# A change to a kernel

A Trainium2 kernel in Tile. Each change is traced through the code before it is run; then its result is given, and at the end why.

## The inputs

From the reference program:

~~~python
D_MODEL = 1024
BATCH = 1
SEQ = 256
DEPTH = 2
HEAD_DIM = 64
EPS = 1e-6
SWA_Q_HEADS = 8
SWA_KV_HEADS = 2
SWA_GROUP = SWA_Q_HEADS // SWA_KV_HEADS
WINDOW = 128
BLOCK = 128
SWA_WIDTH = SWA_Q_HEADS * HEAD_DIM
KV_WIDTH = SWA_KV_HEADS * HEAD_DIM
SSM_WIDTH = D_MODEL // 2
SSM_GROUP_CH = 16
SSM_GROUPS = SSM_WIDTH // SSM_GROUP_CH
SSM_STATE = 64
DT_MIN = 0.001
DT_MAX = 0.1
EVEN_IN = SWA_WIDTH + 2 * KV_WIDTH + SSM_WIDTH
EVEN_MIX = SWA_WIDTH + SSM_WIDTH
SB_HEADS = D_MODEL // HEAD_DIM
SB_WIDTH = SB_HEADS * HEAD_DIM
SB_BLOCK = 128
D_FF = -(-8 * D_MODEL // (3 * 256)) * 256
N_EVEN = (DEPTH + 1) // 2
N_ODD = DEPTH // 2
DEPTH_2 = 1
M_HEADS = 4
M_HEAD_DIM = 128
M_WIDTH = M_HEADS * M_HEAD_DIM
CONV_W = 4
CHUNK = 128
A_HEADS = 8
A_HEAD_DIM = 64
A_WIDTH = A_HEADS * A_HEAD_DIM
DIL_PATTERNS = ((128, 1), (512, 4), (2048, 16))
N_BUCKETS = 32
MAX_DISTANCE = 2048
MIX_WIDTH = M_WIDTH + A_WIDTH
IN_COLS = 3 * M_WIDTH + 2 * M_HEADS + 3 * A_WIDTH
PEER_HEADS = 8
def setup_inputs(seed=0):
    out = dict(first_inputs(seed))
    for name, value in second_inputs(seed + 1).items():
        if name != "x":
            out[name + "_2"] = value
    return out
def setup_inputs(seed=0):
    import zlib
    import numpy as np
    out = dict(_drawn_inputs(seed))
    spreads = {}
    factors = {'even_norm': 7.186,
     'q_norm': 8.0,
     'k_norm': 8.0,
     'sinks': 4.777,
     'ssm_a_re': 8.0,
     'ssm_b_re': 3.072,
     'ssm_b_im': 3.118,
     'ssm_c_re': 3.052,
     'ssm_c_im': 3.043,
     'ssm_b_glu': 8.0,
     'odd_norm': 4.078,
     'norm1_g_2': 4.67,
     'conv_b_2': 6.433,
     'ig_b_2': 200.0,
     'mh_norm_g_2': 8.0,
     'skip_m_2': 8.0,
     'qn_g_2': 8.0,
     'kn_g_2': 8.0,
     'norm2_g_2': 8.0,
     'w_query_2': 5.814,
     'sub_keys1_2': 5.986,
     'sub_keys2_2': 5.9,
     'expert_u_2': 6.449,
     'expert_v_2': 5.792}
    for name, (base, spread) in spreads.items():
        noise = np.random.default_rng([zlib.crc32(name.encode()), seed]).standard_normal(out[name].shape)
        drawn = base * np.exp(spread * noise) if base else spread * noise
        out[name] = __import__('jax').numpy.asarray(drawn.astype(out[name].dtype))
    for name, factor in factors.items():
        out[name] = (out[name] * factor).astype(out[name].dtype)
    return out
~~~

## The kernel

This version passes the check below. Parts that the changes do not touch are left out, as marked.

~~~python
import math
from contextlib import ExitStack
import numpy as np
import concourse.bass as bass
import concourse.tile as tile
from concourse import mybir
from concourse._compat import with_exitstack
F32 = mybir.dt.float32
F32R = mybir.dt.float32r
BF16 = mybir.dt.bfloat16
I32 = mybir.dt.int32
U32 = mybir.dt.uint32
AF = mybir.ActivationFunctionType
OP = mybir.AluOpType
AX = mybir.AxisListType
PSUM = bass.MemoryType.PSUM
DRAM = bass.MemoryType.DRAM
NEG = -1.0e30
# ... lines 19 to 40 left out
LC = 4
GAINS = ("even_norm", "ffn0", "odd_norm", "ffn1", "norm1", "norm2")
# ... lines 43 to 45 left out
def tile_kernel(ctx: ExitStack, tc: tile.TileContext, x, w, eu, ev, pp, cst, rows, ifb, wif, bias, wqk, subk, out, stage=99, dbg=None):
# ... lines 47 to 49 left out
    V = nc.vector
    G = nc.gpsimd
    T = nc.tensor
    S = nc.sync
    def act(o, i, f, **k):
        return A.activation(o, i, f, **k)
    def cp(o, i):
        return A.activation(o, i, AF.Copy)
    def tt(o, a, b, op, e=None):
        return (e or V).tensor_tensor(o, a, b, op=op)
    def mul(o, a, b, e=None):
        return tt(o, a, b, OP.mult, e)
    def add(o, a, b, e=None):
        return tt(o, a, b, OP.add, e)
    def sub(o, a, b, e=None):
        return tt(o, a, b, OP.subtract, e)
    def ts(o, a, s1, s2, op0, op1=None, e=None):
        if op1 is None:
            return (e or V).tensor_scalar(o, a, s1, None, op0=op0)
        return (e or V).tensor_scalar(o, a, s1, s2, op0=op0, op1=op1)
    def stt(o, a, s, b, op0, op1, **k):
        return V.scalar_tensor_tensor(o, a, s, b, op0=op0, op1=op1, **k)
    consts = ctx.enter_context(tc.tile_pool(name="consts", bufs=1))
    acts = ctx.enter_context(tc.tile_pool(name="acts", bufs=1))
    ring = ctx.enter_context(tc.tile_pool(name="ring", bufs=1))
    dram = ctx.enter_context(tc.tile_pool(name="dram", bufs=1, space=DRAM))
    psum = ctx.enter_context(tc.tile_pool(name="psum", bufs=1, space=PSUM))
    def bank(name="mm", bufs=4):
        return psum.tile([128, 512], F32, name=name, tag=name, bufs=bufs)
    class Stream:
# ... lines 80 to 83 left out
        def prefetch(self):
            self.ahead.append(self.load())
        def next(self):
            return self.ahead.pop(0) if self.ahead else self.load()
        def load(self):
            r = self.pool.tile([128, 1024], F32, name="raw", tag="raw", bufs=self.nraw)
            S.dma_start(r, self.ap[self.i])
            self.i += 1
            hi = ring.tile([128, 1024], F32R, name="whi", tag="whi", bufs=self.nh)
            lo = ring.tile([128, 1024], F32R, name="wlo", tag="wlo", bufs=self.nh)
# ... lines 94 to 96 left out
    def split(hi, lo, src, eng_hi="a"):
        if eng_hi == "a":
            cp(hi, src)
        else:
            V.tensor_copy(hi, src)
        sub(lo, src, hi.bitcast(F32))
# ... lines 103 to 105 left out
    wk = p1.enter_context(tc.tile_pool(name="wk", bufs=1))
# ... lines 107 to 123 left out
    ident = C("ident")
    def row_b(n, pool=None, q=None):
        a, b = RR[n]
        t = pool.tile([128, b - a], F32, name="row_" + n)
        (q or A).dma_start(t, bass.AP(tensor=rows.tensor, offset=rows.offset + a, ap=[[0, 128], [1, b - a]]))
        return t
    W = Stream(w, ring, 4, "w", 3)
# ... lines 131 to 138 left out
        V.tensor_copy(bfp(0), C("ident"))
# ... lines 140 to 142 left out
    def rsqrt(y, v, n, nm, pool=wk, e=G):
        u = pool.tile([128, n], F32, name=nm + "u", tag="rs_u%d" % n, bufs=2)
        ts(y.bitcast(I32), v.bitcast(I32), -0.5, float(0x5F3759DF), OP.mult, OP.add, e)
        for _ in range(3):
# ... lines 147 to 151 left out
    def transpose4(srcs, tag="mm"):
        p = bank(tag)
        for i, s_ in enumerate(srcs):
            T.transpose(p[:, i * 128:(i + 1) * 128], s_, ident)
        return p
    def prep(gain, acc=None):
        gi = GAINS.index(gain)
        ss = wk.tile([128, 4], F32, name="nss", tag="nss", bufs=2)
        pb = [bank() for _ in range(4)]
# ... lines 161 to 175 left out
        for j in range(2):
            for hf in range(2):
                sq = wk.tile([128, 512], F32, name="nsq", tag="nsq", bufs=1)
# ... lines 179 to 196 left out
    def mm_ws(p, hi, lo, off, kn, rh, rl, stride=128):
        seq = ((hi, rh), (lo, rh), (hi, rl))
        for a, (l, r) in enumerate(seq):
            for k in range(kn):
                T.matmul(p, l[:, off + k * stride:off + k * stride + 128], r[:, k, :],
                         start=(a == 0 and k == 0), stop=(a == 2 and k == kn - 1))
    def mm_xs(p, xhi, xlo, hi, lo, first, last):
        T.matmul(p, xhi, hi, start=first, stop=False)
        T.matmul(p, xlo, hi, start=False, stop=False)
        T.matmul(p, xhi, lo, start=False, stop=last)
    def xs_block(n=512, tag="mm"):
        ps = [bank(tag), bank(tag)]
        per = 1024 // n
        for u in range(8 // per):
            hi, lo = W.next()
# ... lines 212 to 218 left out
    def out_accum():
        return [[bank("acc", 4) for _ in range(2)] for _ in range(2)]
    def out_chunk(acc, oh, ol, first, last):
        out_chunks(acc, [(oh, ol)], first, last)
    def out_chunks(acc, os, first, last):
        ws = [W.next() for _ in os]
        for j in range(2):
            sl = slice(j * 128, (j + 1) * 128)
            for i, (oh, ol) in enumerate(os):
                hi, lo = ws[i]
                for hf in range(2):
                    c = slice(hf * 512, (hf + 1) * 512)
                    mm_xs(acc[j][hf], oh[:, sl], ol[:, sl], hi[:, c], lo[:, c], first and i == 0, last and i == len(os) - 1)
    def dump(n, ap):
        if n in dbg:
            S.dma_start(dbg[n], ap)
    def even_layer(_):
        es = ExitStack()
        sb = es.enter_context(tc.tile_pool(name="sb", bufs=1))
        at = st = sb
        ppb = st.tile([128, 1024], F32, name="ppb", tag="ppb")
        dbt = sb.tile([128, 8], F32, name="dbt")
        hmask = sb.tile([128, 2], F32, name="hmask")
        u4 = sb.tile([128, 16, 4, 64], F32, name="u4")
        G.memset(u4[:, :, 0:3, :], 0.0)
        bcd = [st.tile([128, 16, LC, 2, 16], F32, name="bcd%d" % i, tag="bcd%d" % i) for i in range(2)]
        for i in range(2):
            G.memset(bcd[i], 0.0)
        clr = sb.tile([128, 2, 16, LC, 2, 16], F32, name="clr")
        G.memset(clr, 0.0)
# ... lines 249 to 252 left out
        def exp_f32(o, x_):
# ... lines 254 to 257 left out
            ts(ni, r_, 1.0 / math.log(2.0), None, OP.mult)
            V.tensor_copy(nf, ni)
            stt(r_, nf, -0.693359375, r_, OP.mult, OP.add)
            stt(r_, nf, 0.693359375 - math.log(2.0), r_, OP.mult, OP.add)
            ts(sc_, nf, 8388608.0, 127.0 * 8388608.0, OP.mult, OP.add)
            ts(q_, r_, 1.0 / math.factorial(9), None, OP.mult)
            for i_ in range(8, 0, -1):
                stt(q_, q_, 1.0 / math.factorial(i_), r_, OP.add, OP.mult)
            stt(o, q_, 1.0, sc_.bitcast(F32), OP.add, OP.mult)
# ... lines 267 to 272 left out
        kf, rr, tmp = t16("kf"), t16("rr"), t16("tmp")
        ts(ki, ai, 1.0 / (2 * math.pi), None, OP.mult)
# ... lines 275 to 277 left out
        stt(rr, kf, -C1, ai, OP.mult, OP.add)
        stt(rr, kf, -C2, rr, OP.mult, OP.add)
        stt(rr, kf, -C3, rr, OP.mult, OP.add)
        ts(tmp, rr, math.pi, -2 * math.pi, OP.is_gt, OP.mult)
        add(rr, rr, tmp)
        ts(tmp, rr, -math.pi, 2 * math.pi, OP.is_lt, OP.mult)
        add(rr, rr, tmp)
        ts(rr, rr, 3.1415925, -3.1415925, OP.min, OP.max)
        sn, sh, cs = t16("sn"), t16("sh"), t16("cs")
        act(sn, rr, AF.Sin)
        act(sh, rr, AF.Sin, scale=0.5)
        mul(sh, sh, sh)
        ts(cs, sh, -2.0, 1.0, OP.mult, OP.add)
        def cmul(orr, oii, ar_, ai_, br_, bi_, shape, e=None):
            n_ = int(np.prod(shape[1:]))
            if e is G:
                b_ = st.tile([128, 4, 512], F32, name="cmG", tag="cmG")
                t = [b_[:, k, 0:n_] for k in range(4)]
            else:
                t = [st.tile([128, 1024], F32, name="cmV", tag="oq%d" % k)[:, 0:n_] for k in range(4)]
            if len(shape) == 3:
                t = [t_.rearrange("p (s q) -> p s q", s=shape[1]) for t_ in t]
# ... lines 300 to 304 left out
            sub(orr, t1, t2, e)
# ... lines 306 to 308 left out
        pr = st.tile([128, 16, LC + 1], F32, name="pr")
        pi = st.tile([128, 16, LC + 1], F32, name="pi")
# ... lines 311 to 314 left out
        for n in (1, 2):
            b3 = lambda t: t[:, :, n:n + 1].to_broadcast([128, 16, n])
            cmul(pr[:, :, n + 1:2 * n + 1], pi[:, :, n + 1:2 * n + 1], pr[:, :, 1:n + 1], pi[:, :, 1:n + 1],
                 b3(pr), b3(pi), [128, 16, n])
        lm1, den, wr, wi, t0, t1 = (t16(n) for n in ("lm1", "den", "wr", "wi", "t0", "t1"))
# ... lines 320 to 322 left out
        mul(t1, a_im, a_im)
        add(den, t0, t1)
        V.reciprocal(den, den)
        mul(t0, lm1, a_re)
        mul(t1, lim, a_im)
        add(t0, t0, t1)
        mul(wr, t0, den)
        t2, t3 = t16("t2"), t16("t3")
        mul(t2, lim, a_re)
        mul(t3, lm1, a_im)
        sub(t2, t2, t3)
        mul(wi, t2, den)
        W.prefetch()
        r = prep("even_norm")
        uP = sb.tile([128, 4, LC, 64], F32, name="uP")
        tc_ = lambda t: t.rearrange("p (c t) -> p t c", t=LC)
        pu = []
        for m in range(4):
            hi, lo = W.next()
            p = bank()
            mm_ws(p[:, :256], hi, lo, 0, 8, xh, xl)
            pu.append(p)
            if m == 0:
                continue
            if m == 1:
                rb = rows_of(r)
            for i in ((0, 1) if m == 1 else (m,)):
                mul(uP[:, i], tc_(pu[i][:, :256]), tc_(rb))
            if m == 1:
                S.dma_start(ppb, pp[:, PP["b_re"][0]:PP["c_im"][1]])
                S.dma_start(dbt, pp[:, PP["d"][0]:PP["bglu"][1]])
                S.dma_start(hmask, cst[:, CC["hmask"][0]:CC["hmask"][1]])
        dump("u", uP)
        ud = dram.tile([512, 256], F32, name="ud")
        S.dma_start(ud.rearrange("(m q) t -> q m t", m=4), uP.rearrange("q m t c -> q m (t c)"))
        uds = ud.rearrange("(s q) t -> q s t", q=32)
        for d_ in range(LC):
            (S if d_ % 2 else A).dma_start(u4[d_ * 32:(d_ + 1) * 32, :, d_:LC].rearrange("q s t c -> q s (t c)"),
                                           uds[:, :, 0:256 - 64 * d_])
        with tc.issue_after(last_dg[0].ins):
            ec = sb.tile([128, 16, 64], F32, name="ec")
            es_ = sb.tile([128, 16, 64], F32, name="es")
            zr, zi = cs, sn
            for n in range(2):
                nr, ni = t16("zr%d" % n), t16("zi%d" % n)
                cmul(nr, ni, zr, zi, zr, zi, [128, 16], G)
                zr, zi = nr, ni
            G.memset(ec[:, :, 0:1], 1.0)
            G.memset(es_[:, :, 0:1], 0.0)
            n = 1
            while n < 64:
                bz = lambda t: t[:, :, None].to_broadcast([128, 16, n])
                cmul(ec[:, :, n:2 * n], es_[:, :, n:2 * n], ec[:, :, 0:n], es_[:, :, 0:n], bz(zr), bz(zi), [128, 16, n], G)
                if n < 32:
                    nr, ni = t16("zr%d" % (10 + n)), t16("zi%d" % (10 + n))
                    cmul(nr, ni, zr, zi, zr, zi, [128, 16], G)
                    zr, zi = nr, ni
                n *= 2
# ... lines 381 to 389 stand in the diff
        bc = lambda t: t[:, :, None].to_broadcast([128, 16, 16])
        cmul(bbr, bbi, bc(wr), bc(wi), b_re, b_im, [128, 16, 16])
        cneg = st.tile([128, 16, 16], F32, name="cneg")
        ts(cneg, c_im, -1.0, None, OP.mult)
        def outer(outs, j0, terms, tags, e):
            bj = lambda t: t[:, :, j0:j0 + LC, None].to_broadcast([128, 16, LC, 16])
            bm = lambda t: t[:, :, None, :].to_broadcast([128, 16, LC, 16])
            for i, (p1_, m1_, p2_, m2_, op) in enumerate(terms):
                if tags is None:
                    b_ = st.tile([128, 2, 16, LC, 16], F32, name="cmG", tag="cmG")
                    q1, q2 = b_[:, 0], b_[:, 1]
                else:
                    q1, q2 = (st.tile([128, 16, LC, 16], F32, name="oq%d" % k, tag="oq%d" % (tags[i] + k)) for k in range(2))
                mul(q1, bj(p1_), bm(m1_), e)
                mul(q2, bj(p2_), bm(m2_), e)
                for h in range(2):
                    hs = slice(h * 64, (h + 1) * 64)
                    tt(outs[i][hs, :, :, h, :], q1[hs], q2[hs], op, e)
        outer(bcd, 0, ((pr, bbr, pi, bbi, OP.subtract), (pr, bbi, pi, bbr, OP.add)), (0, 2), V)
        outer([clr[:, i] for i in range(2)], 1, ((pr, c_re, pi, cneg, OP.add), (pr, cneg, pi, c_re, OP.subtract)), None, G)
# ... lines 410 to 511 stand in the diff
        return nxt
    def norm_heads(rq, ssv, ssq, r, n, pool, e):
        rbc = lambda t: t[:, :, None].to_broadcast([128, 2, n // 2])
        r2 = pool.tile([128, 2], F32, name="r2")
        mul(r2, r, r, e)
        s3 = ssv.rearrange("p (a b) -> p a b", a=2)
        mul(s3, ssq, rbc(r2), e)
        ts(ssv, ssv, 1.0 / 64, EPS, OP.mult, OP.add, e)
        rsqrt(rq, ssv, n, "q", pool, e)
# ... lines 521 to 588 stand in the diff
            pt = wk.tile([128, 8, 128], F32, name="pt", tag="nxn", bufs=2)
            for q in range(2):
                p = transpose4([sc[:, 4 * q + k, i * 128:(i + 1) * 128] for k in range(4)], tag)
                cp(pt[:, 4 * q:4 * q + 4], p.rearrange("p (h t) -> p h t", h=4))
            for h in range(8):
                T.matmul(po[:, h * 64:(h + 1) * 64], pt[:, h], v_t[:, i, kvof(h), :], start=(i == 0 and h == 0),
                         stop=(i == j), skip_group_check=True)
        o = sb.tile([128, 8, 64], F32, name="oatt", tag="oatt", bufs=2)
        mul(o, po.rearrange("p (h d) -> p h d", d=64), rd[:, :, None].to_broadcast([128, 8, 64]))
        p = transpose4([o[:, 2 * i:2 * i + 2].rearrange("p a b -> p (a b)") for i in range(4)], tag)
        split(oh[:, :, j * 128:(j + 1) * 128], ol[:, :, j * 128:(j + 1) * 128], p.rearrange("p (c t) -> p c t", c=4))
    def dil_attention(sb, qT, kT, v_t, oh, ol, bias_t, mult_t):
        for j in range(2):
            n = 128 * (j + 1)
            sc = sb.tile([128, 8, 256], F32, name="sc", tag="sc", bufs=1)
            for i in range(4):
                for a in range(2):
                    p = bank("acc", 4)
                    r = slice(a * 64, (a + 1) * 64)
                    T.matmul(p[:, :n], qT[r, i, j * 128:(j + 1) * 128], kT[r, i, :n], start=True, stop=True)
                    stt(sc[:, 2 * i + a, :n], p[:, :n], 0.125, bias_t[:, 2 * i + a, 256 - n:], OP.mult, OP.add)
            nm = sb.tile([128, 8], F32, name="nm", tag="nm", bufs=2)
            V.tensor_reduce(nm, sc[:, :, :n], axis=AX.X, op=OP.max, negate=True)
            den = sb.tile([128, 8], F32, name="den8", tag="den8", bufs=2)
            for h in range(8):
                act(sc[:, h, :n], sc[:, h, :n], AF.Exp, bias=nm[:, h:h + 1])
            mul(sc[:, :, :n], sc[:, :, :n], mult_t[:, None, 256 - n:].to_broadcast([128, 8, n]))
            V.tensor_reduce(den, sc[:, :, :n], axis=AX.X, op=OP.add)
            rd = sb.tile([128, 8], F32, name="rd", tag="rd", bufs=2)
            V.reciprocal(rd, den)
            attn_out(sb, j, sc, v_t, lambda h: h, rd, oh, ol, "acc")
    last_act = [None]
    def use_set(name):
        with tc.issue_after(last_act[0].ins):
            A.preload_act_table_set(name)
    def ffn(r, gain):
        es = ExitStack()
        sb = es.enter_context(tc.tile_pool(name="ff", bufs=1))
        acc = out_accum()
        pend = []
        for f in range(22):
            gh, gl = W.next()
            pg = bank()
            mm_ws(pg[:, :256], gh, gl, 0, 8, xh, xl)
            uh, ul = W.next()
            pu = bank()
            mm_ws(pu[:, :256], uh, ul, 0, 8, xh, xl)
            if f == 0:
                rb = rows_of(r)
            g_ = sb.tile([128, 256], F32, name="fg", tag="fg", bufs=2)
            mul(g_, pg[:, :256], rb)
            u_ = sb.tile([128, 256], F32, name="fu", tag="fu", bufs=2)
            mul(u_, pu[:, :256], rb)
            sg = sb.tile([128, 256], F32, name="fsg", tag="fsg", bufs=2)
            last_act[0] = act(sg, g_, AF.Silu)
            h = sb.tile([128, 256], F32, name="fh", tag="fh", bufs=2)
            mul(h, u_, sg)
            hh = sb.tile([128, 256], F32R, name="fhh", tag="fhh", bufs=4)
            hl = sb.tile([128, 256], F32R, name="fhl", tag="fhl", bufs=4)
            split(hh, hl, h)
            pend.append((hh, hl))
            if 1 <= f < 20:
                out_chunks(acc, [pend.pop(0)], f == 1, False)
        out_chunks(acc, pend, False, True)
        W.prefetch()
        nxt = prep(gain, acc)
        es.close()
        return nxt
    def odd_layer(r):
        es = ExitStack()
        sb = es.enter_context(tc.tile_pool(name="sbk", bufs=1))
        use_set("natural_log_exp_and_others")
        negtri, negone = load_c("negtri", sb), load_c("negone", sb)
        v_t = sb.tile([128, 2, 1024], F32, name="ov")
        for blk in range(2):
            ps = xs_block(512)
            for j in range(2):
                act(v_t[:, j, blk * 512:(blk + 1) * 512], ps[j], AF.Copy, scale=r[:, j:j + 1])
        rb = rows_of(r)
        acc = out_accum()
        pend = None
        for c in range(9):
            if c < 8:
                hi, lo = W.next()
                p = bank()
                mm_ws(p[:, :256], hi, lo, 0, 8, xh, xl)
                kT = sb.tile([128, 256], F32, name="okT", tag="okT", bufs=2)
                mul(kT, p[:, :256], rb)
                hi, lo = W.next()
                p = bank()
                mm_ws(p[:, :256], hi, lo, 0, 8, xh, xl)
                qT = sb.tile([128, 256], F32, name="oqT", tag="oqT", bufs=2)
                stt(qT, p[:, :256], 0.125, rb, OP.mult, OP.mult)
                ws = []
                for a in range(2):
                    r = slice(a * 64, (a + 1) * 64)
                    z = bank()
                    T.matmul(z[:, 0:256], kT[r, 0:128], qT[r, 0:256], start=True, stop=False, skip_group_check=True)
                    T.matmul(z[:, 256:384], kT[r, 128:256], qT[r, 128:256], start=False, stop=False, skip_group_check=True)
# ... lines 688 to 690 left out
                    act(e, e, AF.Exp, scale=-1.0)
                    act(e, e, AF.Ln, bias=1.0)
                    spl = sb.tile([128, 384], F32, name="ospl", tag="ospl", bufs=3)
                    stt(spl, zz, 0.0, e, OP.max, OP.add)
                    for o_ in (0, 256):
                        G.affine_select(spl[:, o_:o_ + 128], spl[:, o_:o_ + 128], pattern=[[1, 128]], compare_op=OP.is_gt,
                                        fill=0.0, base=0, channel_multiplier=-1)
                    T.matmul(zz, negtri, spl, start=False, stop=False, skip_group_check=True)
                    T.matmul(z[:, 128:256], negone, spl[:, 256:384], start=False, stop=False, skip_group_check=True)
                    for o_ in (0, 256):
                        T.matmul(z[:, o_:o_ + 128], bfp(0), bfp(1), start=False, stop=o_ == 256, skip_group_check=True)
                    wt = sb.tile([128, 384], F32, name="owt", tag="owt", bufs=4)
                    act(wt, zz, AF.Exp)
                    ws.append(wt)
                cur = ws
            if pend is not None:
                cc = c - 1
                po = bank()
                for a in range(2):
                    hc = slice((2 * cc + a) * 64, (2 * cc + a + 1) * 64)
                    o_ = po[a * 64:(a + 1) * 64]
                    T.matmul(o_[:, 0:256], v_t[:, 0, hc], pend[a][:, 0:256], start=True, stop=False, skip_group_check=True)
                    T.matmul(o_[:, 128:256], v_t[:, 1, hc], pend[a][:, 256:384], start=False, stop=True, skip_group_check=True)
                oh = sb.tile([128, 256], F32R, name="ooh", tag="ooh", bufs=2)
                ol = sb.tile([128, 256], F32R, name="ool", tag="ool", bufs=2)
                split(oh, ol, po[:, 0:256])
                out_chunk(acc, oh, ol, cc == 0, cc == 7)
            pend = cur if c < 8 else None
        W.prefetch()
        nxt = prep("ffn1", acc)
        es.close()
        return nxt
    def norm2():
        r = prep("norm2")
        rb = rows_of(r)
        for k in range(8):
            f = wk.tile([128, 256], F32, name="n2", tag="nxn", bufs=2)
            add(f, xh[:, k].bitcast(F32), xl[:, k].bitcast(F32))
            mul(f, f, rb)
            split(xh[:, k], xl[:, k], f)
    def mix2(r):
        es = ExitStack()
        sb = es.enter_context(tc.tile_pool(name="m2", bufs=1))
        exp4, reset = load_c("exp4", sb, 4), load_c("reset", sb, 4)
        cvt = sb.tile([128, 20], F32, name="cvt")
        S.dma_start(cvt, pp[:, PP["cw"][0]:PP["cb"][1]])
# ... lines 737 to 742 left out
        for m in range(4):
            hi, lo = W.next()
# ... lines 745 to 778 left out
        act(ab, ab, AF.Exp, scale=-1.0)
        act(ab, ab, AF.Ln, bias=1.0)
        stt(ls, fg, 0.0, ab, OP.min, OP.subtract)
        V.tensor_tensor_scan(bcum, reset, ls, 0.0, op0=OP.mult, op1=OP.add)
# ... lines 783 to 795 left out
        act(em, em, AF.Exp, scale=-1.0)
        act(iw, rM[:, 128:256], AF.Exp, scale=-1.0, bias=m1)
        act(w0, ra[:, 0:128], AF.Exp, bias=negM[:, 127:128])
        pc = bank()
        for i, s_ in enumerate((ra[:, 0:128], ra[:, 128:256], em[:, 0:128], em[:, 128:256], iw, w0)):
# ... lines 801 to 803 left out
        qT = sb.tile([128, 4, 256], F32, name="mqT")
        kT = sb.tile([128, 4, 256], F32, name="mkT")
# ... lines 806 to 819 left out
        da = das.enter_context(tc.tile_pool(name="da", bufs=1))
        bias_t = da.tile([128, 8, 256], F32, name="bias_t")
        S.dma_start(bias_t, bias)
        qn_g, kn_g = (row_b(n, da, S) for n in ("qn", "kn"))
        gqk = qn_g
        mul(gqk, qn_g, kn_g)
        qp = xs_block(512, "acc")
        kp = xs_block(512, "acc")
        ssq = da.tile([128, 2, 16], F32, name="ssq2")
        for j in range(2):
            sq = da.tile([128, 16, 64], F32, name="sq2", tag="sq2", bufs=1)
# ... lines 831 to 833 left out
        rq = da.tile([128, 32], F32, name="rq2")
        ssv = da.tile([128, 32], F32, name="ssv2")
        rq3 = norm_heads(rq, ssv, ssq, r, 32, da, V)
        aqT = da.tile([128, 4, 256], F32, name="aqT")
        akT = da.tile([128, 4, 256], F32, name="akT")
        for j in range(2):
            for which, ps, dst in ((0, qp, aqT), (1, kp, akT)):
                qn = da.tile([128, 8, 64], F32, name="qn2", tag="qn2", bufs=2)
# ... lines 842 to 876 left out
        for c in range(2):
            t0 = slice(c * 128, (c + 1) * 128)
            p = bank()
            for h in range(4):
                T.matmul(p[:, h * 128:(h + 1) * 128], exp4[:, h * 128:(h + 1) * 128], negM[:, t0], start=h == 0, stop=False,
                         skip_group_check=True)
# ... lines 883 to 936 left out
        acc = out_accum()
# ... lines 938 to 954 left out
        W.i = 216
        steps = []
    elif only is not None:
        W.i = W_START[only]
# ... lines 959 to 980 left out
    p2 = ctx.enter_context(tc.tile_pool(name="p2", bufs=1))
# ... lines 982 to 994 left out
    def q_step(m):
        hi, lo = W.next()
        p = bank()
        mm_ws(p[:, :256], hi, lo, 0, 8, xh, xl)
        qT = p2.tile([128, 256], F32, name="pqT", tag="cand", bufs=2)
# ... lines 1000 to 1003 left out
        sc = scs[:, m * 256:(m + 1) * 256].rearrange("p (j k) -> p j k", j=2)
# ... lines 1005 to 1035 left out
        V.tensor_reduce(gs, gt, axis=AX.X, op=OP.add)
# ... lines 1037 to 1050 left out
    def top_d(j, i, h):
        d_ = st_j[j]
        oh = p2.tile([128, 16, 16], F32, name="toh", tag="cand", bufs=2)
# ... lines 1054 to 1056 left out
    def top_e(j):
# ... lines 1058 to 1060 left out
        for i, s_ in enumerate((f(d_["e12"][:, 0]), f(d_["e12"][:, 1]), f(d_["gt"]))):
            T.transpose(p[:, i * 128:(i + 1) * 128], s_, ident)
        js = slice(j * 128, (j + 1) * 128)
# ... lines 1064 to 1070 left out
    def u_step(e):
        hi, lo = UW.next()
# ... lines 1073 to 1104 left out
        bg.append((2.4, lambda m=m: top_a(m)))
# ... lines 1106 to 1108 left out
        bg.append((0.2, lambda j=j: top_b0(j)))
        bg += [(2.0, lambda j=j, h=h: top_b(j, h)) for h in range(8)]
        bg.append((1.0, lambda j=j: top_c(j)))
        bg += [(1.0, lambda j=j, i=i, h=h: top_d(j, i, h)) for i in range(2) for h in range(8)]
        bg.append((0.3, lambda j=j: top_e(j)))
    UW = Stream(eu, ring, 4, "u", 3)
# ... lines 1115 to 1127 left out
    VW = Stream(ev, ring, 4, "u", 3)
    acc = out_accum()
# ... lines 1130 to 1132 left out
    for e in range(128):
        hi, lo = VW.next()
# ... lines 1135 to 1150 left out
def _xs(Wm, n=512):
    K, N = Wm.shape
    per = 1024 // n
# ... lines 1154 to 1187 left out
def pack(I):
    I = {k: np.asarray(v) for k, v in I.items()}
# ... lines 1190 to 1206 left out
    oq, ok, ov = _ws(od[:, :1024]), _ws(od[:, 1024:2048]), _xs(od[:, 2048:])
# ... lines 1208 to 1250 left out
    bias = np.where(ok_[:, None], I["rel_bias_2"][_bucket(d)].transpose(0, 2, 1), np.float32(NEG)).astype(np.float32)
# ... lines 1252 to 1256 left out
def kernel(**inputs):
# ... lines 1258 to 1262 left out
    for name in ORDER:
        a = packed[name]
        arrays[f"in_{name}_dram"] = a
        args.append(nc.dram_tensor(f"in_{name}_dram", a.shape, mybir.dt.from_np(a.dtype), kind="ExternalInput").ap())
# ... lines 1267 to 1271 left out
~~~

## The check

Each version is built for the chip and then run in the instruction-level simulator with its race detector on. The run must end, and the outputs must be finite and agree with the reference within bounds. A version can fail by a data race, a semaphore race, a deadlock, NaN or inf, wrong values, a read of memory that it has not written, or a refusal by the build. The simulator fills memory that was never written with NaN and refuses most reads of bytes that still belong to an earlier tile. Tile gives a tile its slot at its first write; tiles of one tag take their slots in the order in which the code first writes them, while other ready work may be reordered; a deadlock over slots is found when the kernel is built.

## Change 1, to the kernel above

~~~diff
--- before.py
+++ after.py
@@ -381,9 +381,9 @@
         qp = xs_block(512, "acc")
         kvp = xs_block(256, "acc")
         late_consts()
-        oh = at.tile([128, 4, 256], F32R, name="oh")
-        ol = at.tile([128, 4, 256], F32R, name="ol")
-        sw = swa_inputs(at, qp, kvp, r)
+        row_small = lambda n: row_b(n, sb, S)
+        qn_g, kn_g, sk = row_small("q_norm"), row_small("k_norm"), row_small("sinks")
+        mul(kn_g, qn_g, kn_g)
         b_re, b_im, c_re, c_im = (ppb[:, i * 256:(i + 1) * 256].rearrange("p (s q) -> p s q", s=16) for i in range(4))
         bbt = st.tile([128, 2, 16, 16], F32, name="bbt", tag="bbt")
         bbr, bbi = bbt[:, 0], bbt[:, 1]
@@ -410,102 +410,8 @@
         rho_t = sb.tile([128, 16, 64], F32, name="rho_t")
         cp(rho_t, rho[:, :, None].to_broadcast([128, 16, 64]))
         G.memset(rho_t[:, :, 0:1], 0.0)
-        bct = [[sb.tile([128, 8, 128], F32, name="bct%d%d" % (i, q), tag="oq%d" % (2 * i + q)) for q in range(2)]
-               for i in range(2)]
-        for q in range(4):
-            for i in range(2):
-                p = transpose4([bcd[i][:, 4 * q + k].rearrange("p j h q -> p (j h q)") for k in range(4)])
-                cp(bct[i][q // 2][:, 4 * (q % 2):4 * (q % 2) + 4, :], p.rearrange("p (s n) -> p s n", s=4))
-        f2 = lambda t: t.rearrange("p s c -> p (s c)")
-        hms = []
-        for half in range(2):
-            sr = slice(half * 8, half * 8 + 8)
-            sp = [bank(), bank()]
-            for s8 in range(8):
-                for i in range(2):
-                    T.matmul(sp[i][:, s8 * 64:(s8 + 1) * 64], bct[i][half][:, s8], u4[:, half * 8 + s8, LC - 1],
-                             start=True, stop=True)
-            ecf, esf, rhf = f2(ec[:, sr]), f2(es_[:, sr]), f2(rho_t[:, sr])
-            hm = sb.tile([128, 2, 8, 64], F32, name="hm", tag="oq%d" % half)
-            hms.append(hm)
-            V.memset(hm[:, :, :, 0:1], 0.0)
-            g_ = [wk.tile([128, 2, 512], F32, name="g", tag="nxn", bufs=2) for _ in range(2)]
-            g1, g2, g3, g4 = g_[0][:, 0], g_[0][:, 1], g_[1][:, 0], g_[1][:, 1]
-            mul(g1, sp[0], ecf)
-            mul(g2, sp[1], esf)
-            add(g1, g1, g2)
-            mul(g3, sp[1], ecf)
-            mul(g4, sp[0], esf)
-            sub(g3, g3, g4)
-            gr, gi = g2, g4
-            V.tensor_tensor_scan(gr, rhf, g1, 0.0, op0=OP.mult, op1=OP.add)
-            V.tensor_tensor_scan(gi, rhf, g3, 0.0, op0=OP.mult, op1=OP.add)
-            for i, (a_, b_, o_) in enumerate(((ecf, esf, OP.subtract), (esf, ecf, OP.add))):
-                mul(g1, gr, a_)
-                mul(g3, gi, b_)
-                v8 = lambda t: t.rearrange("p (s c) -> p s c", s=8)[:, :, 0:63]
-                tt(hm[:, i, :, 1:64], v8(g1), v8(g3), o_)
-        swa_sinks(at, *sw, oh, ol, (0,))
-        kt = sb.tile([128, 16, 32], F32, name="kt", tag="bbt")
-        p = bank()
-        for s_ in range(16):
-            for i in range(2):
-                T.matmul(p[:, s_ * 16:(s_ + 1) * 16], bcd[i][:, s_].rearrange("p j h q -> p (j h q)"),
-                         (c_re, cneg)[i][:, s_], start=i == 0, stop=i == 1)
-        mul(kt.rearrange("p s (h q) -> p s h q", h=2), p[:, 0:256].rearrange("p (s q) -> p s q", s=16)[:, :, None, :].to_broadcast([128, 16, 2, 16]),
-            hmask[:, None, :, None].to_broadcast([128, 16, 2, 16]))
-        swa_sinks(at, *sw, oh, ol, (1,))
-        yc = sb.tile([128, 16, 64], F32, name="yc", tag="cmG")
-        yT = sb.tile([128, 4, 256], F32, name="yT", tag="qT")
-        yg = sb.tile([128, 4, 256], F32, name="yg", tag="bcd0")
-        yhl = sb.tile([128, 2, 4, 256], F32R, name="yhl", tag="bcd1")
-        yh, yl = yhl[:, 0], yhl[:, 1]
-        yb = [bank(), bank()]
-        for mp in range(2):
-            for m in (2 * mp, 2 * mp + 1):
-                for q in range(4):
-                    T.matmul(yb[mp][q * 32:(q + 1) * 32, (m % 2) * 256:(m % 2 + 1) * 256], kt[:, 4 * m + q],
-                             u4[:, 4 * m + q].rearrange("p t c -> p (t c)"), start=m % 2 == 0, stop=False, skip_group_check=True)
-        for mp in range(2):
-            sr = slice(mp * 8, mp * 8 + 8)
-            m2 = slice(mp * 2, mp * 2 + 2)
-            p = bank()
-            for s8 in range(8):
-                s_ = mp * 8 + s8
-                for i in range(2):
-                    T.matmul(p[:, s8 * 64:(s8 + 1) * 64], clr[:, i, s_].rearrange("p j h q -> p (j h q)"), hms[mp][:, i, s8],
-                             start=i == 0, stop=i == 1)
-            cp(yc[:, sr], p.rearrange("p (s c) -> p s c", s=8))
-            y4 = yb[mp].rearrange("p (m t c) -> p m t c", m=2, t=LC)
-            for q in range(4):
-                for t_ in range(LC):
-                    T.matmul(y4[q * 32:(q + 1) * 32, :, t_], ident[:, t_ * 32:(t_ + 1) * 32], yc[:, mp * 8 + q:mp * 8 + 8:4],
-                             start=False, stop=t_ == LC - 1, skip_group_check=True)
-            for m in range(2 * mp, 2 * mp + 2):
-                stt(yT[:, m], uP[:, m].rearrange("p t c -> p (t c)"), dbt[:, m:m + 1], yb[mp][:, (m % 2) * 256:(m % 2 + 1) * 256],
-                    OP.mult, OP.add)
-            act(yg[:, m2], yT[:, m2], AF.Gelu_apprx_tanh)
-            split(yh[:, m2], yl[:, m2], yg[:, m2])
-        acc = out_accum()
-        out_chunks(acc, [(oh[:, k], ol[:, k]) for k in range(2)], True, False)
-        out_chunks(acc, [(oh[:, k], ol[:, k]) for k in range(2, 4)], False, False)
-        os_ = sb.tile([128, 4, 256], F32, name="os", tag="oq0")
-        soh = sb.tile([128, 4, 256], F32R, name="soh", tag="oq1")
-        sol = sb.tile([128, 4, 256], F32R, name="sol", tag="oq2")
-        sg4 = sb.tile([128, 4, 256], F32, name="sg", tag="oq3")
-        for m in range(4):
-            if m % 2 == 0:
-                hi, lo = W.next()
-            p = bank()
-            mm_ws(p[:, :256], hi, lo, (m % 2) * 512, 4, yh, yl)
-            sg = sg4[:, m]
-            act(sg, p[:, :256], AF.Sigmoid, bias=dbt[:, 4 + m:5 + m])
-            mul(os_[:, m].rearrange("p (c t) -> p t c", t=LC), yg[:, m].rearrange("p (t c) -> p t c", t=LC),
-                sg.rearrange("p (t c) -> p t c", t=LC))
-            split(soh[:, m], sol[:, m], os_[:, m])
-        dump("os", os_)
-        out_chunk(acc, soh[:, 0], sol[:, 0], False, False)
-        out_chunks(acc, [(soh[:, k], sol[:, k]) for k in range(1, 4)], False, True)
+        with tc.manual_schedule(engines={mybir.EngineType.PE, mybir.EngineType.DVE, mybir.EngineType.Activation}):
+            acc = even_core(sb, r, qp, kvp, kn_g, sk, bcd, bbt, c_re, cneg, clr, u4, uP, ec, es_, rho_t, hmask, dbt)
         W.prefetch()
         nxt = prep("ffn0", acc)
         es.close()
@@ -521,68 +427,280 @@
         rq3 = rq.rearrange("p (a b) -> p a b", a=2)
         mul(rq3, rq3, rbc(r), e)
         return rq3
-    def swa_inputs(at, qp, kvp, r):
-        row_small = lambda n: row_b(n, at, S)
-        qn_g, kn_g, sk = row_small("q_norm"), row_small("k_norm"), row_small("sinks")
-        mul(kn_g, qn_g, kn_g)
-        ssq = at.tile([128, 2, 10], F32, name="ssq")
-        v_t = at.tile([128, 2, 2, 64], F32, name="v_t")
-        for j in range(2):
-            sq = at.tile([128, 10, 64], F32, name="sq", tag="sc", bufs=1)
-            act(sq[:, 0:8], qp[j].rearrange("p (h d) -> p h d", d=64), AF.Square)
-            act(sq[:, 8:10], kvp[j][:, 0:128].rearrange("p (h d) -> p h d", d=64), AF.Square)
-            act(v_t[:, j], kvp[j][:, 128:256].rearrange("p (a d) -> p a d", a=2), AF.Copy, scale=r[:, j:j + 1])
+    def even_core(sb, r, qp, kvp, kn_g, sk, bcd, bbt, c_re, cneg, clr, u4, uP, ec, es_, rho_t, hmask, dbt):
+        H8 = lambda t: t.rearrange("p (h d) -> p h d", d=64)
+        oh = sb.tile([128, 4, 256], F32R, name="oh")
+        ol = sb.tile([128, 4, 256], F32R, name="ol")
+        ssq = sb.tile([128, 2, 10], F32, name="ssq")
+        v_t = sb.tile([128, 2, 2, 64], F32, name="v_t")
+        rq = sb.tile([128, 20], F32, name="rq")
+        ssv = sb.tile([128, 20], F32, name="ssv")
+        qT = sb.tile([128, 4, 256], F32, name="qT", tag="qT")
+        kT = sb.tile([128, 256], F32, name="kT")
+        at = [{}, {}]
+        def squares(j):
+            sq = sb.tile([128, 10, 64], F32, name="sq", tag="sc", bufs=1)
+            act(sq[:, 0:8], H8(qp[j]), AF.Square)
+            act(sq[:, 8:10], H8(kvp[j][:, 0:128]), AF.Square)
+            act(v_t[:, j], H8(kvp[j][:, 128:256]), AF.Copy, scale=r[:, j:j + 1])
             V.tensor_reduce(ssq[:, j], sq, axis=AX.X, op=OP.add)
-        rq = at.tile([128, 20], F32, name="rq")
-        ssv = at.tile([128, 20], F32, name="ssv")
-        rq3 = norm_heads(rq, ssv, ssq, r, 20, at, V)
-        qT = at.tile([128, 4, 256], F32, name="qT", tag="qT")
-        kT = at.tile([128, 256], F32, name="kT")
-        for j in range(2):
+        def heads(j, rq3):
+            qn = sb.tile([128, 8, 64], F32, name="qn", tag="oatt", bufs=2)
+            mul(qn, H8(qp[j]), rq3[:, j, 0:8, None].to_broadcast([128, 8, 64]))
+            kn = sb.tile([128, 2, 64], F32, name="kn", tag="kn", bufs=2)
+            mul(kn, H8(kvp[j][:, 0:128]), rq3[:, j, 8:10, None].to_broadcast([128, 2, 64]))
+            mul(kn, kn, kn_g[:, None, :].to_broadcast([128, 2, 64]))
+            at[j].update(qn=qn, kn=kn)
+        def heads_T(j):
             js = slice(j * 128, (j + 1) * 128)
-            qn = at.tile([128, 8, 64], F32, name="qn", tag="oatt", bufs=2)
-            mul(qn, qp[j].rearrange("p (h d) -> p h d", d=64), rq3[:, j, 0:8, None].to_broadcast([128, 8, 64]))
-            kn = at.tile([128, 2, 64], F32, name="kn", tag="kn", bufs=2)
-            mul(kn, kvp[j][:, 0:128].rearrange("p (h d) -> p h d", d=64), rq3[:, j, 8:10, None].to_broadcast([128, 2, 64]))
-            mul(kn, kn, kn_g[:, None, :].to_broadcast([128, 2, 64]))
-            p = transpose4([qn[:, 2 * i:2 * i + 2].rearrange("p a b -> p (a b)") for i in range(4)])
+            qn, kn = at[j]["qn"], at[j]["kn"]
+            p = transpose4([qn[:, 2 * i:2 * i + 2].rearrange("p a b -> p (a b)") for i in range(4)], "acc")
             act(qT[:, :, js], p.rearrange("p (c t) -> p c t", c=4), AF.Copy, scale=0.125)
-            p = bank()
+            p = bank("acc")
             T.transpose(p[:, :128], kn.rearrange("p a b -> p (a b)"), ident)
             cp(kT[:, js], p[:, :128])
-        return qT, kT, v_t, sk
-    def swa_sinks(at, qT, kT, v_t, sk, oh, ol, js_):
-        for j in js_:
+        def scores(j):
             n = 128 * (j + 1)
             js = slice(j * 128, (j + 1) * 128)
-            pb = [bank("acc", 4) for _ in range(4)]
-            mx = at.tile([128, 4, 2], F32, name="mx", tag="mx", bufs=2)
-            for b in range(2):
-                for a in range(2):
-                    p = pb[2 * b + a]
-                    r = slice(a * 64, (a + 1) * 64)
-                    for i in range(2):
+            nb = 2 * (j + 1)
+            per = 8 // nb
+            pb = [bank("acc") for _ in range(nb)]
+            for b in range(nb // 2):
+                for a_ in range(2):
+                    p = pb[2 * b + a_]
+                    rr = slice(a_ * 64, (a_ + 1) * 64)
+                    for i in range(per):
                         o = p[:, i * n:(i + 1) * n]
-                        T.matmul(o, qT[r, 2 * b + i, js], kT[r, :n], start=i == 0, stop=False, skip_group_check=True)
+                        T.matmul(o, qT[rr, per * b + i, js], kT[rr, :n], start=i == 0, stop=False, skip_group_check=True)
                         T.matmul(o, bfp(0), swab[:, 256 - n:], start=False, stop=True, skip_group_check=True)
-                    V.tensor_reduce(mx[:, 2 * b:2 * b + 2, a], p[:, 0:2 * n].rearrange("p (i s) -> p i s", i=2), axis=AX.X, op=OP.max)
+            at[j].update(pb=pb, n=n, per=per)
+        def smax(j):
+            n, per, pb = at[j]["n"], at[j]["per"], at[j]["pb"]
+            mx = sb.tile([128, 4, 2], F32, name="mx", tag="mx", bufs=2)
+            for k, p in enumerate(pb):
+                b, a_ = k // 2, k % 2
+                V.tensor_reduce(mx[:, per * b:per * b + per, a_], p[:, 0:per * n].rearrange("p (i s) -> p i s", i=per), axis=AX.X,
+                                op=OP.max)
             mx = mx.rearrange("p i a -> p (i a)")
             tt(mx, mx, sk, OP.max)
-            nm = at.tile([128, 8], F32, name="nm", tag="nm", bufs=2)
+            nm = sb.tile([128, 8], F32, name="nm", tag="nm", bufs=2)
             ts(nm, mx, -1.0, None, OP.mult)
-            den = at.tile([128, 8], F32, name="den8", tag="den8", bufs=2)
-            sc = at.tile([128, 8, 256], F32, name="sc", tag="sc", bufs=1)
+            e8 = sb.tile([128, 8], F32, name="e8", tag="e8", bufs=2)
+            add(e8, sk, nm)
+            at[j].update(nm=nm, e8=e8)
+        def exps(j):
+            n, per, pb, nm, e8 = (at[j][k] for k in ("n", "per", "pb", "nm", "e8"))
+            den = sb.tile([128, 8], F32, name="den8", tag="den8", bufs=2)
+            sc = sb.tile([128, 8, 256], F32, name="sc", tag="sc", bufs=1)
             for h in range(8):
-                i, a = h // 2, h % 2
-                act(sc[:, h, :n], pb[2 * (i // 2) + a][:, (i % 2) * n:(i % 2 + 1) * n], AF.Exp, bias=nm[:, h:h + 1],
+                i, a_ = h // 2, h % 2
+                act(sc[:, h, :n], pb[2 * (i // per) + a_][:, (i % per) * n:(i % per + 1) * n], AF.Exp, bias=nm[:, h:h + 1],
                     accum_out=den[:, h:h + 1])
-            e8 = at.tile([128, 8], F32, name="e8", tag="e8", bufs=2)
-            add(e8, sk, nm)
             act(e8, e8, AF.Exp)
+            at[j].update(den=den, sc=sc)
+        def recip(j):
+            den, e8 = at[j]["den"], at[j]["e8"]
             add(den, den, e8)
-            rd = at.tile([128, 8], F32, name="rd", tag="rd", bufs=2)
+            rd = sb.tile([128, 8], F32, name="rd", tag="rd", bufs=2)
             V.reciprocal(rd, den)
-            attn_out(at, j, sc, v_t, lambda h: h % 2, rd, oh, ol, "acc")
+            at[j]["rd"] = rd
+        def probs_T(j, i):
+            pt = sb.tile([128, 8, 128], F32, name="pt", tag="oq%d" % (2 + i))
+            for q in range(2):
+                p = transpose4([at[j]["sc"][:, 4 * q + k, i * 128:(i + 1) * 128] for k in range(4)], "acc")
+                cp(pt[:, 4 * q:4 * q + 4], p.rearrange("p (h t) -> p h t", h=4))
+            at[j]["pt%d" % i] = pt
+        def values(j, i):
+            if i == 0:
+                at[j]["po"] = bank("acc")
+            for h in range(8):
+                T.matmul(at[j]["po"][:, h * 64:(h + 1) * 64], at[j]["pt%d" % i][:, h], v_t[:, i, h % 2, :],
+                         start=(i == 0 and h == 0), stop=(i == j), skip_group_check=True)
+        def scaled(j):
+            o = sb.tile([128, 8, 64], F32, name="oatt", tag="oatt", bufs=2)
+            mul(o, H8(at[j]["po"]), at[j]["rd"][:, :, None].to_broadcast([128, 8, 64]))
+            at[j]["o"] = o
+        def out_T(j):
+            at[j]["pT"] = transpose4([at[j]["o"][:, 2 * i:2 * i + 2].rearrange("p a b -> p (a b)") for i in range(4)], "mm")
+        def out_split(j):
+            js = slice(j * 128, (j + 1) * 128)
+            split(oh[:, :, js], ol[:, :, js], at[j]["pT"].rearrange("p (c t) -> p c t", c=4))
+        bct = [[sb.tile([128, 8, 128], F32, name="bct%d%d" % (i, q), tag="oq%d" % (2 * i + q)) for q in range(2)]
+               for i in range(2)]
+        def inputs_T(q):
+            for i in range(2):
+                p = transpose4([bcd[i][:, 4 * q + k].rearrange("p j h q -> p (j h q)") for k in range(4)])
+                cp(bct[i][q // 2][:, 4 * (q % 2):4 * (q % 2) + 4, :], p.rearrange("p (s n) -> p s n", s=4))
+        sp = [None, None]
+        def states(half):
+            sp[half] = [bank(), bank()]
+            for s8 in range(8):
+                for i in range(2):
+                    T.matmul(sp[half][i][:, s8 * 64:(s8 + 1) * 64], bct[i][half][:, s8], u4[:, half * 8 + s8, LC - 1],
+                             start=True, stop=True)
+        kt = sb.tile([128, 16, 32], F32, name="kt", tag="bbt")
+        pk = [None]
+        def taps(ss):
+            if pk[0] is None:
+                pk[0] = bank()
+            for s_ in ss:
+                for i in range(2):
+                    T.matmul(pk[0][:, s_ * 16:(s_ + 1) * 16], bcd[i][:, s_].rearrange("p j h q -> p (j h q)"),
+                             (c_re, cneg)[i][:, s_], start=i == 0, stop=i == 1)
+        def taps_out():
+            mul(kt.rearrange("p s (h q) -> p s h q", h=2),
+                pk[0][:, 0:256].rearrange("p (s q) -> p s q", s=16)[:, :, None, :].to_broadcast([128, 16, 2, 16]),
+                hmask[:, None, :, None].to_broadcast([128, 16, 2, 16]))
+        f2 = lambda t: t.rearrange("p s c -> p (s c)")
+        hms = [None, None]
+        def scan_ops(half):
+            sr = slice(half * 8, half * 8 + 8)
+            ecf, esf, rhf = f2(ec[:, sr]), f2(es_[:, sr]), f2(rho_t[:, sr])
+            hm = sb.tile([128, 2, 8, 64], F32, name="hm", tag="oq%d" % half)
+            hms[half] = hm
+            g_ = [wk.tile([128, 2, 512], F32, name="g", tag="nxn", bufs=2) for _ in range(2)]
+            g1, g2, g3, g4 = g_[0][:, 0], g_[0][:, 1], g_[1][:, 0], g_[1][:, 1]
+            v8 = lambda t: t.rearrange("p (s c) -> p s c", s=8)[:, :, 0:63]
+            s0, s1 = sp[half]
+            return [
+                lambda: mul(g1, s0, ecf),
+                lambda: mul(g2, s1, esf),
+                lambda: mul(g3, s1, ecf),
+                lambda: mul(g4, s0, esf),
+                lambda: add(g1, g1, g2),
+                lambda: sub(g3, g3, g4),
+                lambda: V.tensor_tensor_scan(g2, rhf, g1, 0.0, op0=OP.mult, op1=OP.add),
+                lambda: V.tensor_tensor_scan(g4, rhf, g3, 0.0, op0=OP.mult, op1=OP.add),
+                lambda: V.memset(hm[:, :, :, 0:1], 0.0),
+                lambda: mul(g1, g2, ecf),
+                lambda: mul(g3, g4, esf),
+                lambda: tt(hm[:, 0, :, 1:64], v8(g1), v8(g3), OP.subtract),
+                lambda: mul(g1, g2, esf),
+                lambda: mul(g3, g4, ecf),
+                lambda: tt(hm[:, 1, :, 1:64], v8(g1), v8(g3), OP.add),
+            ]
+        def run(ops):
+            for f in ops:
+                f()
+        yb = [None, None]
+        pc = [None, None]
+        yc = sb.tile([128, 16, 64], F32, name="yc", tag="cmG")
+        def own(mp):
+            yb[mp] = bank()
+            for m in (2 * mp, 2 * mp + 1):
+                for q in range(4):
+                    T.matmul(yb[mp][q * 32:(q + 1) * 32, (m % 2) * 256:(m % 2 + 1) * 256], kt[:, 4 * m + q],
+                             u4[:, 4 * m + q].rearrange("p t c -> p (t c)"), start=m % 2 == 0, stop=False, skip_group_check=True)
+        def carried(mp):
+            pc[mp] = bank()
+            for s8 in range(8):
+                s_ = mp * 8 + s8
+                for i in range(2):
+                    T.matmul(pc[mp][:, s8 * 64:(s8 + 1) * 64], clr[:, i, s_].rearrange("p j h q -> p (j h q)"),
+                             hms[mp][:, i, s8], start=i == 0, stop=i == 1)
+        def carried_out(mp):
+            cp(yc[:, mp * 8:mp * 8 + 8], pc[mp].rearrange("p (s c) -> p s c", s=8))
+        def carried_T(mp):
+            y4 = yb[mp].rearrange("p (m t c) -> p m t c", m=2, t=LC)
+            for q in range(4):
+                for t_ in range(LC):
+                    T.matmul(y4[q * 32:(q + 1) * 32, :, t_], ident[:, t_ * 32:(t_ + 1) * 32], yc[:, mp * 8 + q:mp * 8 + 8:4],
+                             start=False, stop=t_ == LC - 1, skip_group_check=True)
+        def skip(mp):
+            for m in range(2 * mp, 2 * mp + 2):
+                stt(yT[:, m], uP[:, m].rearrange("p t c -> p (t c)"), dbt[:, m:m + 1], yb[mp][:, (m % 2) * 256:(m % 2 + 1) * 256],
+                    OP.mult, OP.add)
+        def gelu(mp):
+            m2 = slice(mp * 2, mp * 2 + 2)
+            act(yg[:, m2], yT[:, m2], AF.Gelu_apprx_tanh)
+            split(yh[:, m2], yl[:, m2], yg[:, m2])
+        W.prefetch()
+        for q in range(4):
+            inputs_T(q)
+        squares(0)
+        squares(1)
+        rq3 = norm_heads(rq, ssv, ssq, r, 20, sb, V)
+        states(0)
+        states(1)
+        heads(0, rq3)
+        heads(1, rq3)
+        heads_T(0)
+        heads_T(1)
+        r0 = scan_ops(0)
+        run(r0[:6])
+        scores(0)
+        taps(range(8))
+        run(r0[6:8])
+        smax(0)
+        exps(0)
+        run(r0[8:])
+        r1 = scan_ops(1)
+        run(r1[:4])
+        probs_T(0, 0)
+        taps(range(8, 16))
+        recip(0)
+        values(0, 0)
+        run(r1[4:6])
+        scaled(0)
+        taps_out()
+        carried(0)
+        scores(1)
+        run(r1[6:8])
+        out_T(0)
+        out_split(0)
+        smax(1)
+        carried_out(0)
+        exps(1)
+        run(r1[8:])
+        own(0)
+        own(1)
+        carried_T(0)
+        recip(1)
+        probs_T(1, 0)
+        carried(1)
+        values(1, 0)
+        carried_out(1)
+        probs_T(1, 1)
+        carried_T(1)
+        values(1, 1)
+        yT = sb.tile([128, 4, 256], F32, name="yT", tag="qT")
+        yg = sb.tile([128, 4, 256], F32, name="yg", tag="bcd0")
+        yhl = sb.tile([128, 2, 4, 256], F32R, name="yhl", tag="bcd1")
+        yh, yl = yhl[:, 0], yhl[:, 1]
+        skip(0)
+        gelu(0)
+        scaled(1)
+        out_T(1)
+        skip(1)
+        out_split(1)
+        gelu(1)
+        acc = out_accum()
+        out_chunk(acc, oh[:, 0], ol[:, 0], True, False)
+        W.prefetch()
+        out_chunk(acc, oh[:, 1], ol[:, 1], False, False)
+        W.prefetch()
+        out_chunk(acc, oh[:, 2], ol[:, 2], False, False)
+        W.prefetch()
+        out_chunk(acc, oh[:, 3], ol[:, 3], False, False)
+        os_ = sb.tile([128, 4, 256], F32, name="os", tag="oq0")
+        soh = sb.tile([128, 4, 256], F32R, name="soh", tag="oq1")
+        sol = sb.tile([128, 4, 256], F32R, name="sol", tag="oq2")
+        sg4 = sb.tile([128, 4, 256], F32, name="sg", tag="oq3")
+        for m in range(4):
+            if m % 2 == 0:
+                hi, lo = W.next()
+                W.prefetch()
+            p = bank()
+            mm_ws(p[:, :256], hi, lo, (m % 2) * 512, 4, yh, yl)
+            sg = sg4[:, m]
+            act(sg, p[:, :256], AF.Sigmoid, bias=dbt[:, 4 + m:5 + m])
+            mul(os_[:, m].rearrange("p (c t) -> p t c", t=LC), yg[:, m].rearrange("p (t c) -> p t c", t=LC),
+                sg.rearrange("p (t c) -> p t c", t=LC))
+            split(soh[:, m], sol[:, m], os_[:, m])
+        dump("os", os_)
+        out_chunk(acc, soh[:, 0], sol[:, 0], False, False)
+        out_chunks(acc, [(soh[:, k], sol[:, k]) for k in range(1, 4)], False, True)
+        return acc
     def attn_out(sb, j, sc, v_t, kvof, rd, oh, ol, tag):
         po = bank(tag, 4)
         for i in range(j + 1):
~~~

### Trace

1. The hunks in order.
- Hunk 1: `swa_inputs(...)` and its `oh`/`ol` leave `even_layer`. The row loads `qn_g, kn_g, sk` and `mul(kn_g, qn_g, kn_g)` stay in `sb`.
- Hunk 2: the inline state, scan, attention, output and GLU code becomes one `even_core(...)` call inside `tc.manual_schedule` for PE, DVE and Activation.
- Hunk 3: `swa_inputs`/`swa_sinks` become small closures in `even_core`, issued in an interleaved list. Tags touched include `oq0..3`, `sc`, `oatt`, `nxn`, `bbt`, `cmG`, `qT`, `bcd0`, `bcd1`, and PSUM `mm` and `acc` (4 banks each). `pt` moves from `nxn` to `oq2`/`oq3`. `scores(0)` uses 2 banks instead of 4. `W.prefetch()` calls are added.

2. Names and arguments. `even_core` takes 18 parameters and the call passes 18 in the same order. `bfp`, `swab`, `ident`, `wk`, `W` and `LC` come from the enclosing function, where the old helpers also found them. `at` is now `[{}, {}]`. Each key is stored before it is read: `qn, kn` by `heads`, `pb, n, per` by `scores`, `nm, e8` by `smax`, `den, sc` by `exps`, `rd` by `recip`, `pt0, pt1` by `probs_T`, `po` by `values(j, 0)`, `o` by `scaled`, `pT` by `out_T`. `scan_ops(half)` unpacks `sp[half]` after `states(half)` has set it. All are bound in time.

3. Does the new score layout address the right heads? For j=0: n=128, nb=2, per=4. Bank a_ gets `qT[rr, i]` at columns i*128 for i=0..3, which fills 512 columns, one 2 KiB bank. `exps` reads `pb[2 * (i // 4) + a_]` at `(i % 4) * 128` for head 2i+a_; head 7 is bank 1, columns 384:512. `smax` writes `mx[:, 0:4, a_]`, all eight values over two banks. For j=1: nb=4, per=2, n=256; head 5 has i=2, a_=1, bank 3, columns 0:256, and `scores` put b=1, i=0, `qT[rr, 2]` there. Every element is written before its read.

4. Do the accumulate bits hold with four groups per bank? `start=i == 0` clears the bank at the first group. For i=1..3 the first matmul finds clear bits in its own columns and overwrites, then the `swab` matmul adds. The Trainium skill (PSUM) states that a matmul without `first_mm` overwrites where the bit is clear. Groups use disjoint columns, and no later start falls in that bank. `own` starts once per quadrant at even m and fills the other 256 columns at odd m; `carried_T` then adds, with no start in that bank between.

5. `acc` banks by trip. `qp` and `kvp` hold all four. `squares` and both `heads` read them before `heads_T(0)` needs a bank, so all four become free without PE. `heads_T` takes four, each evacuated by ACT. `scores(0)` takes two, freed by `smax(0)`/`exps(0)`; `probs_T(0, 0)` takes two, and `values(0, 0)` one. `scores(1)` wants all four: `po` is released by `scaled(0)`, whose DVE predecessors are `recip(0)` and `r1[4:6]`, none needing `scores(1)`. `exps(1)` then frees these four before `probs_T(1, 0)`. `out_accum` finally needs `po` released by `scaled(1)`, which precedes `out_chunk` and depends on `values(1, 1)`, `recip(1)` and, through the DVE order, on `skip(0)` and `gelu(0)`, all listed before `out_accum`. No circle.

6. `mm` banks. After `states(1)` the four are sp0 and sp1. `taps` needs one: `run(r0[:6])` reads both sp0 banks and stands earlier on DVE, behind `heads`. sp1 is freed by `r1[:4]`. At `own(0)` the live ones are at most pk, pc0 and pT0, so yb0 is the fourth. `own(1)` needs one back: pk goes with `taps_out`, which `own` requires anyway. At `carried(1)` live are yb0, yb1 and possibly none of the earlier three, since `carried_out(0)` and `out_split(0)` stand before `exps(1)` on ACT. pT1 makes at most four. It fits.

7. Can the three fixed queues wait on each other? ACT: `out_split(0)`, `carried_out(0)`, `exps(1)`. DVE: `scaled(0)`, `taps_out`, `r1[6:8]`, `out_split(0)`, `smax(1)`, `r1[8:]`, `recip(1)`. PE: `values(0, 0)`, `taps` second half already issued before it, `carried(0)`, `scores(1)`, `out_T(0)`, `own`, `carried_T(0)`, `probs_T(1, 0)`, `carried(1)`. `out_T(0)` needs `scaled(0)`, earlier on DVE. `carried_T(0)` needs `carried_out(0)`, which precedes `exps(1)`. `carried(1)` needs `r1[8:]`, which precedes `recip(1)`. Each edge points to something earlier in the listed code order, so a topological order exists.

8. Reused SBUF tags. `hm` for half 0 takes `oq0` after bct00 was read by `states(0)`; half 1 takes `oq1` after `states(1)`. `pt` (8*128*4 = 4096 bytes, the old `oq` size) takes `oq2`, whose bct10 ended at `states(0)`; `probs_T(1, 0)` takes it again after `values(0, 0)`. `probs_T(1, 1)` takes `oq3`. `os_`, `soh`, `sol`, `sg4` come after `carried(0)`, `carried(1)`, `values(1, 0)`, `values(1, 1)`. `sc`: squares twice, then `exps(0)`; `exps(1)` writes after `probs_T(0, 0)`. `nxn`: the two `g` tiles of `r0` end at `run(r0[8:])`, before the first op of `r1`. `yT` follows `scores(1)`; `yg` and `yhl` follow the second `taps`; `kt` follows the `bbt` readers.

9. Scan arithmetic. The old loop formed g2·ecf − g4·esf and g2·esf + g4·ecf. The list gives the same, with g1 and g3 reused only after `hm[:, 0]` is written. The zero column is set by `V.memset` before `carried` reads it. Same values. All new vector operands start at partition 0, and no DVE instruction takes two PSUM inputs.

10. Weights. The ring has `nh`=3. L0 is prefetched first and used by `out_chunk` 0; L1, L2 and L3 are prefetched after chunks 0, 1 and 2, so L3 needs L0's slot, whose matmuls are already earlier on PE. GLU takes L4 and L5 (L5 prefetched), then L6 goes to `soh[:, 0]`, and `out_chunks` holds L7, L8, L9 together: three slots, their predecessors all used. The old order was four, two, four tiles: ten, in the same order. The split lines of `load` are left out; the `whi` and `wlo` slots wait on earlier matmuls.

11. Forecast. No step led to a failure. The riskiest new access is `scores(1)` taking all four `acc` banks in a fixed PE order; the earlier `scaled(0)` on DVE, which depends on nothing after it, closes it. The remaining doubt is how `manual_schedule` treats the hidden instructions. A pass is expected.

Verdict before the run: it passes the check (chance of passing: 83 in 100).

### Result

The version passed the check.

## Why change 1 passed

A near version deadlocked:

~~~text
DeadlockException: Deadlock detected!
Tile raw_1311 (needed by I-1312, InstDMACopy from kernel.py::90) is waiting for a slot of tag 'raw' (without tag= or offset=, a tile's tag is its name) of pool 'ring' (bufs=4); all of that tag's slots are held by raw_1247, raw_1265, raw_1283, raw_1305.
Tile acc_1059 (needed by I-1060, InstMatmult from kernel.py::155) is waiting for a slot of tag 'acc' (without tag= or offset=, a tile's tag is its name) of pool 'psum' (bufs=4); all of that tag's slots are held by acc_1037, acc_1038, acc_1039, acc_1040.
If the tiles on a line above must be live at the same time, raise bufs= for their tag or give some of them another tag.
[cut]
~~~

From that version to this one:

~~~diff
--- before.py
+++ after.py
@@ -522,5 +522,5 @@
             at[j]["o"] = o
         def out_T(j):
-            at[j]["pT"] = transpose4([at[j]["o"][:, 2 * i:2 * i + 2].rearrange("p a b -> p (a b)") for i in range(4)], "acc")
+            at[j]["pT"] = transpose4([at[j]["o"][:, 2 * i:2 * i + 2].rearrange("p a b -> p (a b)") for i in range(4)], "mm")
         def out_split(j):
             js = slice(j * 128, (j + 1) * 128)
~~~

The tightest place is between `scores(1)` and `exps(1)`. `scores(1)` sets nb = 4, so it takes all four `acc` banks. `out_T(0)` comes next and takes its bank through `transpose4(..., "mm")`. At that point `mm` holds at most `pk` and `pc[0]` from the listed steps, because the four state banks were read by `r0[:6]` and `r1[:4]`. A bank is therefore free.

In the near version the same line said `"acc"`. A slot there returns only after `smax(1)` and `exps(1)` have read the score banks. `manual_schedule` keeps DVE and ACT in the written order, and `out_split(0)` stands before both of those steps on both engines. It needs the bank from `out_T(0)`, so the circle closes.

The message fits: `acc_1059` waits while `acc_1037` to `acc_1040`, four consecutive names, hold the tag. They are likely the `scores(1)` banks; the message names no closure. The `raw_1311` line is likely a consequence, weight loads stalled behind the stopped engines. The rule, a tile waits until a slot of its tag is released, comes from the message; the fixed order comes from `with tc.manual_schedule(...)`.

The trace in hindsight. The forecast was right. Step 6 decided it by counting `pT0` among the `mm` banks, and step 7 by the engine orders. Neither says that tag `acc` for that transpose would close a circle. Step 11 names `scores(1)` and `scaled(0)`, the neighbouring hazard, rather than the bank of `out_T(0)`. Recounted: 18 parameters, 4096 bytes for `pt`, ten weight tiles and the bank tallies of steps 5 and 6 hold. Step 2 is wrong on one small point: it says that `LC` comes from the enclosing function, but `LC = 4` stands at module level; the name is bound either way. 

Step 10's `nh`=3 rests on the constructor of `Stream`, which is left out; the message confirms only bufs=4 for `raw`. The pass settles step 11's doubt about `manual_schedule` in the checker; it settles nothing about the chip.

To carry over. When code is moved into a fixed engine order, check for each bank request whether the holders of that tag can be released by instructions that stand earlier on their engines than the consumer of the new bank. A stage that takes every slot of a tag leaves none for an interleaved transpose of that tag.
